# A change to a kernel

A Trainium2 kernel in raw Bass. Each change is traced through the code before it is run; then its result is given, and at the end why.

## The inputs

From the reference program:

~~~python
D_MODEL = 1024
BATCH = 1
SEQ = 1024
DEPTH = 1
DEC_BATCH = 1
DEC_SEQ = 64
PAST_LEN = 2048
CHUNK = 64
SB_HEADS = 16
SB_HEAD_DIM = 64
SB_WIDTH = SB_HEADS * SB_HEAD_DIM
SB_BLOCK = 128
GM_GROUPS = 8
GM_GROUP_DIM = 128
GM_WIDTH = GM_GROUPS * GM_GROUP_DIM
GM_CHUNK = 128
D_FF = 2816
CONV_WIDTH = 3
EPS = 1e-6
IN_WIDTH = 2 * GM_WIDTH + 3 * SB_WIDTH
kernel_name = "hybrid_stream_gmlp_stickbreak_convffn"
_drawn_inputs = setup_inputs
def setup_inputs(seed: int = 0) -> dict:
    key = jax.random.key(seed)
    ks = jax.random.split(key, 32)
    f32 = jnp.float32
    def nrm(k, shape, scale):
        return jax.random.normal(k, shape, f32) * scale
    def gain(k, shape):
        return 1.0 + 0.02 * jax.random.normal(k, shape, f32)
    L = DEPTH
    return {
        "x_prompt": nrm(ks[0], (BATCH, SEQ, D_MODEL), 1.0),
        "x_sample": nrm(ks[1], (DEC_BATCH, DEC_SEQ, D_MODEL), 1.0),
        "cache_sb_k": nrm(ks[2], (L, DEC_BATCH, PAST_LEN, SB_HEADS, SB_HEAD_DIM), 1.0),
        "cache_sb_v": nrm(ks[3], (L, DEC_BATCH, PAST_LEN, SB_HEADS, SB_HEAD_DIM), 1.0),
        "state_ffn_conv": nrm(ks[4], (L, DEC_BATCH, CONV_WIDTH - 1, 2 * D_FF), 1.0),
        "g_pre_mix": gain(ks[5], (L, D_MODEL)),
        "w_in": nrm(ks[6], (L, D_MODEL, IN_WIDTH), D_MODEL ** -0.5),
        "ln_v_g": gain(ks[7], (L, GM_WIDTH)),
        "ln_v_b": nrm(ks[8], (L, GM_WIDTH), 0.02),
        "w_s": nrm(ks[9], (L, GM_GROUPS, GM_CHUNK, GM_CHUNK), 0.5 * GM_CHUNK ** -0.5),
        "b_s": gain(ks[10], (L, GM_GROUPS, GM_CHUNK)),
        "w_gate": nrm(ks[11], (L, D_MODEL, 2 * D_MODEL), D_MODEL ** -0.5),
        "b_gate": nrm(ks[12], (L, 2 * D_MODEL), 0.01),
        "w_branch_a": nrm(ks[13], (L, GM_WIDTH, D_MODEL), GM_WIDTH ** -0.5),
        "w_branch_b": nrm(ks[14], (L, SB_WIDTH, D_MODEL), SB_WIDTH ** -0.5),
        "w_o": nrm(ks[15], (L, D_MODEL, D_MODEL), D_MODEL ** -0.5),
        "g_post_mix": gain(ks[16], (L, D_MODEL)),
        "g_pre_ffn": gain(ks[17], (L, D_MODEL)),
        "w_up": nrm(ks[18], (L, D_MODEL, 2 * D_FF), D_MODEL ** -0.5),
        "w_conv": nrm(ks[19], (L, CONV_WIDTH, 2 * D_FF), CONV_WIDTH ** -0.5),
        "b_conv": nrm(ks[20], (L, 2 * D_FF), 0.02),
        "w_down": nrm(ks[21], (L, D_FF, D_MODEL), D_FF ** -0.5),
        "g_post_ffn": gain(ks[22], (L, D_MODEL)),
    }
def setup_inputs(seed=0):
    import zlib
    import numpy as np
    out = dict(_drawn_inputs(seed))
    spreads = {}
    factors = {'ln_v_g': 22.955,
     'ln_v_b': 24.162,
     'b_s': 5.163,
     'b_gate': 8.0,
     'g_post_mix': 3.481,
     'g_pre_ffn': 2.776,
     'b_conv': 3.462,
     'g_post_ffn': 49.63,
     'cache_sb_k': 3.872}
    for name, (base, spread) in spreads.items():
        noise = np.random.default_rng([zlib.crc32(name.encode()), seed]).standard_normal(out[name].shape)
        drawn = base * np.exp(spread * noise) if base else spread * noise
        out[name] = __import__('jax').numpy.asarray(drawn.astype(out[name].dtype))
    for name, factor in factors.items():
        out[name] = (out[name] * factor).astype(out[name].dtype)
    return out
~~~

## The kernel

This version passes the check below. Parts that the changes do not touch are left out, as marked.

~~~python
import itertools
from contextlib import ExitStack
import concourse.bass as bass
from concourse import mybir
from concourse.alu_op_type import AluOpType as ALU
ACT = mybir.ActivationFunctionType
F32 = mybir.dt.float32
F32R = mybir.dt.float32r
I32 = mybir.dt.int32
P = 128
D = 1024
KT = D // P
SEQ, DEC, PAST = 1024, 64, 2048
HEADS, DH = 16, 64
PAIRS = HEADS // 2
# ... lines 16 to 18 left out
GAP = 2
# ... lines 20 to 37 left out
        self.nc, self.at, self.end = nc, start, start + size
# ... lines 39 to 58 left out
    def __init__(self, eng, sem, start=0):
        self.eng, self.sem, self.n = eng, sem, start
# ... lines 61 to 64 left out
class Weights:
# ... lines 66 to 73 left out
        self.raw, self.hi, self.lo = buffers
        self.raw_ready = [s("raw_ready0"), s("raw_ready1")]
        self.split, self.passed = s("weights_split"), s("split_passed")
# ... lines 77 to 79 left out
        for sem in self.raw_ready:
            sp.sem_inc(sem, 16)
    def load(self, sp, n, parity, src, tiles):
        sp.wait_ge(self.split, n * 2 + 2)
        sp.dma_start(self.raw[:, parity, :].rearrange("p (k c) -> p k c", k=tiles), src).then_inc(self.raw_ready[parity], 16)
    def split_one(self, pool, n, uses, slot, parity):
        pool.wait_ge(self.raw_ready[parity], (uses + 1) * 16)
        hold(pool, self.passed)
        self.nc.gpsimd.tensor_scalar(self.hi[:, slot, :], self.raw[:, parity, :], 1.0, 0.0,
                                     ALU.mult, ALU.add).then_inc(self.split, 1)
        pool.wait_ge(self.split, n * 2 + (self.CREDIT + 1))
        self.nc.gpsimd.tensor_tensor(self.lo[:, slot, :], self.raw[:, parity, :],
                                     self.hi[:, slot, :].bitcast(F32), ALU.subtract).then_inc(self.split, 1)
# ... lines 93 to 112 left out
        last = eng.memset(a[:, :, GAP + SEQ:SCOL].bitcast(F32), 0.0)
# ... lines 114 to 117 left out
Q_FIRST = 5
# ... lines 119 to 129 left out
        self.yb = dram("yb_scratch", (KT, P, COLS))
# ... lines 131 to 134 left out
def build_layer(nc, a, o):
    base = (nc.sbuf_base + 63) // 64 * 64
    small = Place(nc, base, 3072)
# ... lines 138 to 156 left out
    ring = (w_raw, nc.alloc_sbuf_tensor_at("w_hi", [P, 3, SLOT], F32R, offset=hi_at),
            nc.alloc_sbuf_tensor_at("w_lo", [P, 3, SLOT], F32R, offset=lo_at))
# ... lines 159 to 168 left out
    with ExitStack() as whole:
        kept = Sems(nc, whole, "kept")
        with nc.psum_tensor("ps_open", [P, 512], F32) as ps_open:
            units = phase_project(nc, a, o, d, ident, par, hT, ring, kept, ps_open, wide_end, end - wide_end)
            units = phase_prompt_attention(nc, a, d, ident, par, hT, ring, kept, units, ps_open, ahead, spare(), narrow_end, end - narrow_end)
            units = phase_sample_attention(nc, a, d, ident, par, hT, yT, ring, over, kept, units, ps_open, ahead, spare(), narrow_end, end - narrow_end)
# ... lines 175 to 184 left out
def feature_part(nc, out, ring, slot, pair, chunk, first=0, count=3 * KT):
    c = slice(chunk * CH, (chunk + 1) * CH)
    for at in range(first, first + count):
# ... lines 188 to 191 left out
        last = nc.tensor.matmul(out[:, 0:CH], stat[:, slot, w], mov[:, k, c], start=(at == 0), stop=(at == 3 * KT - 1))
    return last
def phase_project(nc, a, o, d, ident, par, hT, weights, kept, ps_open, start, size):
    KINDS = "V" * KT + "K" * KT + "U" * KT + "B" * KT + "Q" * Q_FIRST
    FROM = {"U": 0, "V": D, "Q": 2 * D, "K": 3 * D, "B": 4 * D}
    NB = len(KINDS)
    U0, B0 = 2 * KT, 3 * KT
    SLOTS = 3
    WIDE = TILES * P
    w_in = a["w_in"][0].rearrange("(k p) c -> p k c", p=P)
# ... lines 202 to 216 left out
    units = {"gv_stored": 1}
    for b in range(2):
        units[f"hi_stored{b}"] = hi_units(NB + (NB + b) % 2)
        units[f"lo_stored{b}"] = lo_units(NB + (NB + b) % 2)
        units[f"tok_stored{b}"] = tok_units(3 * KT + (3 * KT + b) % 2)
    with ExitStack() as ctx:
        s = Sems(nc, ctx, "p1")
        f = Place(nc, start, size)
        ring = Weights(nc, s, weights)
# ... lines 226 to 229 left out
        hi = [f("p1_hi0", [P, WIDE]), f("p1_hi1", [P, WIDE])]
        lo = [f("p1_lo0", [P, WIDE]), f("p1_lo1", [P, WIDE])]
# ... lines 232 to 250 left out
        def line_of(n):
            return lo[0][:, 0:COLS] if n == 2 else line[n % 2][:, :]
        def tiles(buf):
            return buf[:].rearrange("p (m c) -> p m c", c=P)
        with nc.Block() as block:
            @block.sync
            def _(sp):
# ... lines 258 to 263 stand in the diff
                    h = splits_before(n)
                    if kind == "U":
                        sp.wait_ge(s("ya"), j + 1)
                        sp.dma_start(d.ya[j], hi[b][:, 0:COLS]).then_inc(kept(f"hi_stored{b}"), 16)
                    if kind in "QK":
                        sp.wait_ge(s("hi"), h + 1)
                        sp.dma_start((d.q_hi if kind == "Q" else d.k_hi)[j], hi[b][:, 0:COLS]).then_inc(kept(f"hi_stored{b}"), 16)
                        sp.wait_ge(s("lo"), h + 1)
                        sp.dma_start((d.q_lo if kind == "Q" else d.k_lo)[j], lo[b][:, 0:COLS]).then_inc(kept(f"lo_stored{b}"), 16)
# ... lines 273 to 278 left out
                    if kind == "B":
                        sp.wait_ge(s("hi"), h + 1)
                        sp.dma_start(d.v_hi[0:SEQ].rearrange("(m p) c -> p m c", p=P)[:, :, c],
                                     tiles(hi[b])[:, 0:TILES - 1, :]).then_inc(kept(f"hi_stored{b}"), 16)
                        sp.dma_start(d.v_hi[SEQ:SEQ + DEC, c], tiles(hi[b])[0:DEC, TILES - 1, :]).then_inc(kept(f"hi_stored{b}"), 16)
                        sp.wait_ge(s("lo"), h + 1)
                        sp.dma_start(d.v_lo[0:SEQ].rearrange("(m p) c -> p m c", p=P)[:, :, c],
                                     tiles(lo[b])[:, 0:TILES - 1, :]).then_inc(kept(f"lo_stored{b}"), 16)
                        sp.dma_start(d.v_lo[SEQ:SEQ + DEC, c], tiles(lo[b])[0:DEC, TILES - 1, :]).then_inc(kept(f"lo_stored{b}"), 16)
                for m in range(TILES):
                    src = a["x_prompt"][0, m * P:(m + 1) * P, :] if m < TILES - 1 else a["x_sample"][0]
                    sp.dma_start(x_tok[0:rows(m), m, :], src).then_inc(s(f"x_ready{m}"), 16)
                    if m == 0:
                        load(0)
                    if m == 2:
                        sp.dma_start(g_row[:, :], a["g_pre_mix"].to_broadcast([P, D])).then_inc(s("g_ready"), 16)
                    if m == 5:
                        load(1)
                load(2)
                sp.dma_start(ws[:], a["w_s"][0].rearrange("g t s -> t g s")).then_inc(s("ws_ready"), 16)
                load(3)
                sp.dma_start(lng[:, :], a["ln_v_g"].to_broadcast([P, D])).then_inc(s("ln_ready"), 16)
                sp.dma_start(lnb[:, :], a["ln_v_b"].to_broadcast([P, D])).then_inc(s("ln_ready"), 16)
                sp.dma_start(bs[:].rearrange("p g t -> p (g t)"),
                             a["b_s"].rearrange("o g t -> o (g t)").to_broadcast([P, GROUPS * P])).then_inc(s("bs_ready"), 16)
# ... lines 304 to 309 stand in the diff
                    if n >= 1:
                        store(n - 1)
                store(NB - 1)
            @block.gpsimd
            def _(pool):
                def low(n):
                    kind, b, h = KINDS[n], n % 2, splits_before(n)
                    pool.wait_ge(s("hi"), h + 1)
# ... lines 318 to 323 left out
                    nc.gpsimd.tensor_tensor(lo[b][:, 0:size].bitcast(F32R), src[:, 0:size], hi[b][:, 0:size],
                                            ALU.subtract).then_inc(s("lo"), 1)
# ... lines 326 to 330 left out
                for n in range(SLOTS):
                    ring.split_one(pool, n, n // 2, n, n % 2)
# ... lines 333 to 335 left out
                for n in range(NB):
                    if n >= 1 and KINDS[n - 1] in "QKB":
                        low(n - 1)
                    if n + SLOTS <= NB:
                        pool.wait_ge(s("group"), ENDS[n])
                        ring.split_one(pool, n + SLOTS, (n + SLOTS) // 2, n % SLOTS, (n + SLOTS) % 2)
# ... lines 342 to 498 left out
            def _(dve):
# ... lines 500 to 502 left out
                nc.vector.sem_inc(s("ss_zero"), 1)
# ... lines 504 to 511 left out
                for m0 in range(0, TILES, 3):
# ... lines 513 to 519 left out
                    for m in range(m0, m0 + 3):
                        r = rows(m)
                        nc.vector.scalar_tensor_tensor(out=x_tok[0:r, m, :], in0=x_tok[0:r, m, :], scalar=rstd[0:r, m:m + 1],
                                                       in1=g_row[0:r, :], op0=ALU.mult, op1=ALU.mult).then_inc(s("h_ready"), 1)
# ... lines 524 to 538 left out
                for m in range(TILES):
                    r = rows(m)
                    ch.step(nc.vector.scalar_tensor_tensor(out=v_tok[0:r, m, :], in0=v_tok[0:r, m, :], scalar=mv[0:r, m, 0:1],
                                                           in1=lng[0:r, :], op0=ALU.subtract, op1=ALU.mult))
                    nc.vector.scalar_tensor_tensor(out=v_tok[0:r, m, :], in0=v_tok[0:r, m, :], scalar=rstd[0:r, m:m + 1],
                                                   in1=lnb[0:r, :], op0=ALU.mult, op1=ALU.add).then_inc(s("v_normed"), 1)
                for g in range(GROUPS):
# ... lines 546 to 548 left out
                    if g < 2:
                        dve.wait_ge(s("lo"), splits_before(n - 2) + 1)
                    for t in range(3):
# ... lines 552 to 554 left out
                        count = 1 if t == 2 else 4
                        dst = hi[b][:, col(m):col(m) + count * size].rearrange("p (m c) -> p m c", c=size)
                        src = psA[:, t, 0:count * size].rearrange("p (m c) -> p m c", c=size)
                        bias = bs[:, g, 0:size].unsqueeze(1).to_broadcast([P, count, size])
                        nc.vector.tensor_tensor(dst, src, bias, ALU.add).then_inc(s("mix_taken"), 1)
                    dve.wait_ge(s("mix_taken"), 3 * g + 3)
                    dve.wait_ge(s("line"), ENDS[n])
                    nc.vector.tensor_tensor(hi[b][:, GAP:COLS], hi[b][:, GAP:COLS], line[b][:, GAP:COLS], ALU.mult).then_inc(s("ya"), 1)
                n, b = NB - 1, (NB - 1) % 2
                dve.wait_ge(s("hi"), splits_before(n) + 1)
                dve.wait_ge(kept(f"lo_stored{b}"), 16 * lo_units(n))
                dve.wait_ge(s("lo"), splits_before(n))
                nc.vector.tensor_tensor(lo[b][:, 0:COLS].bitcast(F32R), line[b][:, 0:COLS], hi[b][:, 0:COLS],
                                        ALU.subtract).then_inc(s("lo"), 1)
    return units
def gate_columns(g):
    return slice(g * P, g * P + P)
def phase_prompt_attention(nc, a, d, ident, par, hT, weights, kept, units, ps_open, ahead, small, start, size):
    QT = SEQ // P
    TURNS = (3, 0, 2, 1)
    PW = 4 * HEADS
    LEAD = 2
    SHARE = {3: (12, 12), 0: (16,), 2: (11, 11), 1: (10,)}
    QB = KT - Q_FIRST
    NQ = NCH * QB
# ... lines 580 to 585 stand in the diff
    k_past = a["cache_sb_k"][0, 0].rearrange("(n p) h e -> p n (h e)", p=P)
    def head(w):
        return w // 4
# ... lines 589 to 594 left out
    ZBEFORE = list(itertools.accumulate([0] + [len(parts(tile_of(b))) for b in range(2 * PW)]))
    UNITS = [(w, g) for w in range(PW) for g in range(1 if TURNS[w % 4] < 2 else 2)]
    LAST_UNIT = {w: k for k, (w, g) in enumerate(UNITS)}
    FIRST_UNIT = {w: LAST_UNIT[w] - (1 if TURNS[w % 4] >= 2 else 0) for w in range(PW)}
    def scored(k):
        w, g = UNITS[k]
        if w + LEAD >= PW:
# ... lines 602 to 607 left out
    def shared_out(total, units):
        weights = list(itertools.accumulate([0] + [share(k) for k in units]))
# ... lines 610 to 613 left out
    DBEFORE = list(itertools.accumulate([FIRST + BETWEEN] + COUNTS))
# ... lines 615 to 617 left out
    def blocks_ended(k):
        return DBEFORE[k] // (9 * KT) if k >= 0 else 0
    def gate_units(b):
        return len(range(b, NE - NQ, GST))
    with ExitStack() as ctx:
        s = Sems(nc, ctx, "p4")
        f = Place(nc, start, size)
        ring = Weights(nc, s, weights)
        raw_k, stage = ahead
        kT = f("p4_kT", [P, 2, 2, SEQ], F32R)
        f.at += 2 * COLS * 4
        qT = f("p4_qT", [P, 2, SEQ], F32R)
        v2 = f("p4_v", [P, 2, QT, 2, DH], F32R)
# ... lines 631 to 640 stand in the diff
               ctx.enter_context(nc.psum_tensor("p4_psD2", [P, 512], F32))]
        psZ = ctx.enter_context(nc.psum_tensor("p4_psZ", [P, 2, 512], F32))
        psT = ctx.enter_context(nc.psum_tensor("p4_psT", [P, 2, 4, P], F32))
        psY = ctx.enter_context(nc.psum_tensor("p4_psY", [P, 512], F32))
        def slot(n):
            return (n + 1) % 2
        with nc.Block() as block:
            @block.sync
            def _(sp):
                def load_kq(h):
                    b, p, at = h % 2, h // 2, DH * (h % 2)
                    if p >= Q_FIRST:
                        for half in range(2):
                            sp.wait_ge(s(f"q_stored{half}"), 32 * ((NCH * (p - Q_FIRST + 1) + 1 - half) // 2))
                    if h >= 2:
                        sp.wait_ge(s("z"), ZBEFORE[8 * (h - 1)])
                    for half in (slice(0, DH), slice(DH, P)):
                        sp.dma_start(kT[half, b, 0, :].bitcast(F32), d.k_hi[p, at:at + DH, GAP:GAP + SEQ]).then_inc(s(f"kq_ready{b}"), 16)
                        sp.dma_start(kT[half, b, 1, :].bitcast(F32), d.k_lo[p, at:at + DH, GAP:GAP + SEQ]).then_inc(s(f"kq_ready{b}"), 16)
                    sp.dma_start(qT[0:DH, b, :].bitcast(F32), d.q_hi[p, at:at + DH, GAP:GAP + SEQ]).then_inc(s(f"kq_ready{b}"), 16)
                    sp.dma_start(qT[DH:P, b, :].bitcast(F32), d.q_lo[p, at:at + DH, GAP:GAP + SEQ]).then_inc(s(f"kq_ready{b}"), 16)
                def load_v(h):
# ... lines 663 to 665 left out
                    for part, src in enumerate((d.v_hi, d.v_lo)):
                        rows_h = src[0:SEQ, h * DH:(h + 1) * DH].rearrange("(m p) c -> p m c", p=P)
                        sp.dma_start(v2[:, b, :, part, :].bitcast(F32), rows_h).then_inc(s(f"v_ready{b}"), 16)
                def load_w(n):
                    if n < QB:
# ... lines 671 to 680 stand in the diff
                        sp.wait_ge(s(f"q_stored{b}"), 32 * ((NQ + 1 - b) // 2))
                    sp.dma_start(stage[:, j, :], d.ya[j]).then_inc(kept(f"ya_ready{j}"), 16)
                def load_raw_k():
                    sp.wait_ge(s("z"), ZBEFORE[8 * (HEADS - 1)])
                    sp.dma_start(raw_k[:], k_past[:, :, 0:P]).then_inc(kept("raw_k_ahead"), 16)
                def store_q(e):
                    j, c, b = Q_FIRST + e // NCH, slice(e % NCH * CH, (e % NCH + 1) * CH), e % 2
# ... lines 688 to 691 left out
                def store_gate(e):
                    g, c, b = e // NCH - QB, e % NCH, (e - NQ) % GST
                    sp.wait_ge(s("emptied"), e + 1)
                    sp.dma_start((d.ga[g] if g < KT else d.gb[g - KT])[:, c * CH:(c + 1) * CH], gates[:, b, :]).then_inc(kept(f"gate_stored{b}"), 16)
                def store_y(w):
# ... lines 697 to 708 stand in the diff
                load_v(1)
                for k, (w, g) in enumerate(UNITS):
                    for e in range(groups_ended(k - 1), groups_ended(k)):
                        if e < NQ:
# ... lines 713 to 721 stand in the diff
                            load_w_ahead(n + 4)
                    if g == 0 and w >= 2:
# ... lines 724 to 737 left out
                for w in (PW - 2, PW - 1):
                    store_y(w)
            @block.gpsimd
            def _(pool):
                def weigh(b):
# ... lines 743 to 745 left out
                    nc.gpsimd.tensor_tensor(wt[:, b % 6, 0:n - 1], wt[:, b % 6, 0:n - 1], rest[:, b % 4, 1:n],
                                            ALU.mult).then_inc(s("weights"), 1)
# ... lines 748 to 754 stand in the diff
                    nc.gpsimd.tensor_tensor(stage[:, b, 2 * CH:3 * CH].bitcast(F32R), stage[:, b, 0:CH], stage[:, b, CH:2 * CH],
                                            ALU.subtract).then_inc(s("q_lo"), 1)
                ring.start_pool(pool, 1)
                nc.gpsimd.memset(plain[:], 0.0).then_inc(s("mask_made"), 1)
                pool.wait_ge(s("mask_made"), 1)
                nc.gpsimd.affine_select(out=plain[:, 1, :], in_=plain[:, 1, :], compare_op=ALU.is_gt, fill=MASKED, base=0,
                                        pattern=[[-1, P]], channel_multiplier=1).then_inc(s("mask_made"), 1)
                pool.wait_ge(s("mask_made"), 2)
# ... lines 763 to 768 stand in the diff
                for b in range(2 * LEAD):
# ... lines 770 to 781 stand in the diff
            def _(pe):
                def score(b, part):
# ... lines 784 to 797 left out
                    if masked:
                        at, which = (0, 0) if i % 4 == 0 else (i * P - c - P, 1)
                        last = nc.tensor.matmul(psZ[:, z % 2, at:at + 2 * P], unit_r[:], mask[:, which, :], start=False, stop=True)
# ... lines 801 to 829 left out
                def fill(at, count):
                    while count:
# ... lines 832 to 842 left out
                        at, count = at + now, count - now
                pe.wait_ge(kept("opened"), 1)
                pe.sem_inc(s("group"), 1)
                fill(PART, FIRST - PART)
                pe.wait_ge(s("mask_made"), 3)
# ... lines 848 to 852 left out
                for k in range(len(UNITS)):
                    turn(k)
                    pieces = [(b, part) for b in scored(k) for part in range(len(parts(tile_of(b))))]
                    at, count = DBEFORE[k], dense(k)
# ... lines 857 to 866 left out
                feature_part(nc, psD[NE % 3], ring, slot(DB), hT, 0).then_inc(kept("sample_opened"), 1)
            @block.scalar
            def _(act):
# ... lines 870 to 888 left out
                def gate(e):
# ... lines 890 to 892 left out
                    if e - NQ >= GST:
                        act.wait_ge(kept(f"gate_stored{b}"), 16 * ((e - NQ) // GST))
# ... lines 895 to 909 left out
                def y_low_rows(w):
# ... lines 911 to 913 left out
                    nc.scalar.activation(ytmp[:, :], psY[64:128, 0:2 * P], ACT.Copy).then_inc(s("y_low"), 1)
# ... lines 915 to 928 left out
                y_low_rows(PW - 1)
            @block.vector
            def _(dve):
                def scan(b):
# ... lines 933 to 936 left out
                    nc.vector.tensor_tensor_scan(src, src, src, 1.0, ALU.mult, ALU.bypass).then_inc(s("scanned"), 1)
                def split_lo(k):
                    w, g = UNITS[k]
                    for half in range(2):
                        n = min(4, tile_of(2 * w + half) + 1 - 4 * g)
                        q = slice(half * P, (half + 1) * P)
                        dve.wait_ge(s("aT_hi"), 2 * k + half + 1)
                        nc.vector.tensor_tensor(aT[:, k % 2, 0:n, 1, q], psT[:, half, 0:n, :],
# ... lines 945 to 953 stand in the diff
                    split_lo(k)
                    for b in scored(k):
                        scan(b)
# ... lines 957 to 963 stand in the diff
    TK = PT + 1
    HALF = 1024
# ... lines 966 to 971 left out
    LATE = 2 * KT - G_FIRST
    NG = NCH * LATE
    GB = LATE + KT
    NE = NCH * GB
    SWAP = LATE - 1
    LAST = GB - 1
    HALVES = 4
    GST = 4
# ... lines 980 to 1006 left out
        at = BEFORE[max(i, 0)]
# ... lines 1008 to 1011 left out
    def blocks_ended(i):
        return BEFORE[max(i, 0)] // (9 * KT)
# ... lines 1014 to 1017 left out
    with ExitStack() as ctx:
        s = Sems(nc, ctx, "p3")
        f = Place(nc, start, size)
        ring = Weights(nc, s, weights)
        across = Weights(nc, s, (weights[0], over[:, :, 0, :], over[:, :, 1, :]))
# ... lines 1023 to 1037 left out
        unit_r = small("p3_unit", [P, P], F32R)
        plain = small("p3_mask_plain", [P, 2, DEC])
        mask = small("p3_mask", [P, DEC], F32R)
        ytmp = small("p3_ytmp", [P, P])
        yb = small("p3_yb", [P, PAIRS, DEC])
# ... lines 1043 to 1045 left out
        psY = ctx.enter_context(nc.psum_tensor("p3_psY", [P, 512], F32))
        halves = (slice(0, DH), slice(DH, P))
        def slot(n):
            return n % 2
        def bank(e):
            if e == NG - 2:
                return psY
# ... lines 1053 to 1062 left out
        def ya_lows(eng, count):
            if count >= 1:
                eng.wait_ge(s("yaT_lo0"), (count + 1) // 2)
            if count >= 2:
                eng.wait_ge(s("yaT_lo1"), count // 2)
        with nc.Block() as block:
            @block.sync
            def _(sp):
# ... lines 1071 to 1089 left out
                    for part, src in enumerate((d.v_hi, d.v_lo)):
                        sp.dma_start(v2[0:DEC, PT, part, :].bitcast(F32), src[SEQ:SEQ + DEC, p * P:(p + 1) * P]).then_inc(s("new_v"), 16)
                def load_ya(j):
# ... lines 1093 to 1102 stand in the diff
                def load_gate(e):
                    sp.wait_ge(kept(f"ta_stored{e % GST}"), 16 * (e // GST))
                    n, c = e // NCH - LATE, e % NCH
                    sp.dma_start(gates[:, e % GST, :], d.ga[n][:, c * CH:(c + 1) * CH]).then_inc(s(f"gate_ready{e % GST}"), 16)
                def store_ta(e):
# ... lines 1108 to 1114 left out
                    sp.dma_start(dst[:, c * CH:(c + 1) * CH], gates[:, e % GST, :]).then_inc(kept(f"ta_stored{e % GST}"), 16)
                for name, count in units.items():
                    sp.wait_ge(kept(name), 16 * count)
                for sem in ring.raw_ready:
                    sp.sem_inc(sem, 16)
                sp.sem_inc(s("raw_k0"), 16)
# ... lines 1121 to 1126 left out
                load_w(2)
# ... lines 1128 to 1131 left out
                for i, (t, what) in enumerate(FLAT):
# ... lines 1133 to 1154 left out
                    for n in range(blocks_ended(i - 2), blocks_ended(i - 1)):
                        if n + 3 <= GB:
                            load_w(n + 3)
                        if n + 3 == GB + 1:
                            load_w_ahead(n + 3)
                for e in range(groups_ended(len(FLAT) - 2), NE):
                    store_ta(e)
            @block.gpsimd
            def _(pool):
# ... lines 1164 to 1170 stand in the diff
                        pool.wait_ge(s("av"), p)
                    else:
                        ya_lows(pool, IN_V)
                    nc.gpsimd.tensor_scalar(v2[:, 0:PT, 0, :], raw_v[:], 1.0, 0.0, ALU.mult, ALU.add).then_inc(s("v_split"), 1)
# ... lines 1175 to 1177 left out
                def weigh_high(p):
                    pool.wait_ge(s("scanned"), 2 * p + 1)
                    nc.gpsimd.tensor_tensor(wt[:, p % 2, HALF:KEYS - 1], wt[:, p % 2, HALF:KEYS - 1], rest[:, HALF + 1:KEYS],
                                            ALU.mult).then_inc(s("weights_high"), 1)
                def ya_lo(j):
                    pool.wait_ge(s("yaT_hi"), j + 1)
                    nc.gpsimd.tensor_tensor(yaT[1][:, j, :], ya_row(j), yaT[0][:, j, :].bitcast(F32),
                                            ALU.subtract).then_inc(s("yaT_lo0"), 1)
                ring.start_pool(pool, 1)
                nc.gpsimd.memset(plain[:], 0.0).then_inc(s("mask_made"), 1)
                pool.wait_ge(s("mask_made"), 1)
                for h in range(2):
                    nc.gpsimd.affine_select(out=plain[:, h, :], in_=plain[:, h, :], compare_op=ALU.is_gt, fill=MASKED, base=-DEC * h,
                                            pattern=[[-1, DEC]], channel_multiplier=1).then_inc(s("mask_made"), 1)
                pool.wait_ge(kept("w_ahead"), 16)
                split_w(1)
                for i, (t, what) in enumerate(FLAT):
# ... lines 1195 to 1200 left out
                            ya_lo(j)
                    for n in range(blocks_ended(i - 1), blocks_ended(i)):
                        if n + 2 < GB:
# ... lines 1204 to 1210 stand in the diff
                    p, n = t, ZN * t + g
                    if g == 0:
                        pe.wait_ge(s("lo"), last_of(p, "K"))
# ... lines 1214 to 1222 left out
                    if masked:
                        last = nc.tensor.matmul(psZ[:, n % 2, size - DEC:size], unit_r[:], mask[:], start=False, stop=True)
                    last.then_inc(s("z"), 1)
                def item(t, what):
                    n = NUMBER[(t, what)]
                    p = pair_of(t, what[0])
                    if n >= 3:
                        pe.wait_ge(s("lo"), n - 2)
# ... lines 1231 to 1242 left out
                def weighted_sum(p):
                    pe.wait_ge(s("lo"), last_of(p, "A"))
# ... lines 1245 to 1254 left out
                def fill(at, count):
                    while count:
                        e, first = at // PART, at % PART
                        n, c = e // NCH, e % NCH
                        if n == SWAP or n == LAST:
                            swap_part(at - 9 * KT * n, n)
                            at, count = at + 1, count - 1
# ... lines 1262 to 1277 left out
                        at, count = at + now, count - now
# ... lines 1279 to 1321 left out
            def _(act):
# ... lines 1323 to 1353 left out
                def gate(e):
# ... lines 1355 to 1357 left out
                    if e >= GST:
                        act.wait_ge(kept(f"ta_stored{e % GST}"), 16 * (e // GST))
# ... lines 1360 to 1368 left out
                def yb_hi(k):
# ... lines 1370 to 1374 left out
                    nc.scalar.activation(yaT[0][:, k, GAP:GAP + SEQ], yb_row(k), ACT.Copy).then_inc(s("yb_hi"), 1)
                for name, count in units.items():
                    act.wait_ge(kept(name), 16 * count)
# ... lines 1378 to 1394 left out
                nc.scalar.activation(yaT[0][:, :, SCOL:COLS], yb[:], ACT.Copy).then_inc(s("yb_hi"), 1)
            @block.vector
            def _(dve):
                def item(t, what):
                    n, g = NUMBER[(t, what)], int(what[1])
                    dve.wait_ge(s("hi"), n + 1)
                    if what[0] == "K":
                        c = slice(512 * g, 512 * g + 512)
                        nc.vector.tensor_tensor(kT_lo[:, c], psR[:, n % 3].rearrange("p t c -> p (t c)"), kT_hi[:, c].bitcast(F32),
                                                ALU.subtract).then_inc(s("lo"), 1)
# ... lines 1405 to 1408 left out
                    nc.vector.tensor_tensor(aT[0:r, k, 1, :], psR[0:r, n % 3, 0:k.stop - k.start, :], aT[0:r, k, 0, :].bitcast(F32),
                                            ALU.subtract).then_inc(s("lo"), 1)
                def scan_high(t):
                    dve.wait_ge(s("beta"), ZN * t + 3)
                    src = rest[:, KEYS - 1:HALF - 1:-1]
                    nc.vector.tensor_tensor_scan(src, src, src, 1.0, ALU.mult, ALU.bypass).then_inc(s("scanned"), 1)
                def scan_low(t):
# ... lines 1416 to 1418 left out
                    nc.vector.tensor_tensor_scan(src, src, src, 1.0, ALU.mult, ALU.bypass).then_inc(s("scanned"), 1)
                def weigh_low(t):
                    dve.wait_ge(s("scanned"), 2 * t + 2)
                    nc.vector.tensor_tensor(wt[:, t % 2, 0:HALF], wt[:, t % 2, 0:HALF], rest[:, 1:HALF + 1],
                                            ALU.mult).then_inc(s("weights_low"), 1)
                def gated(e):
                    dve.wait_ge(s("group"), e + 1)
                    dve.wait_ge(s(f"gate_ready{e % GST}"), 16 * (e // GST + 1 - first_gate(e % GST)))
                    nc.vector.tensor_tensor(gates[:, e % GST, :], bank(e)[:, 0:CH], gates[:, e % GST, :], ALU.mult).then_inc(s("ta"), 1)
                def y_sum(p):
                    dve.wait_ge(s("y_low"), p + 1)
                    for h in halves:
                        nc.vector.tensor_tensor(yb[h, p, :], psY[h, h], ytmp[h, h], ALU.add).then_inc(s("y"), 1)
                def yb_lo(k):
                    dve.wait_ge(s("yb_hi"), k + 1)
                    nc.vector.tensor_tensor(yaT[1][:, k, GAP:GAP + SEQ], yb_row(k), yaT[0][:, k, GAP:GAP + SEQ].bitcast(F32),
                                            ALU.subtract).then_inc(s("yb_lo"), 1)
                def ya_lo(j):
                    dve.wait_ge(s("yaT_hi"), j + 1)
                    nc.vector.tensor_tensor(yaT[1][:, j, :], ya_row(j), yaT[0][:, j, :].bitcast(F32),
                                            ALU.subtract).then_inc(s("yaT_lo1"), 1)
                nc.vector.memset(q_hi[:].bitcast(F32), 0.0)
                nc.vector.memset(q_lo[:].bitcast(F32), 0.0)
                nc.vector.tensor_copy(unit_r[:], ident[:])
                dve.wait_ge(s("mask_made"), 3)
                for n, h in enumerate(halves):
                    last = nc.vector.tensor_copy(mask[h, :], plain[h, n, :])
                last.then_inc(s("cleared"), 1)
                for i, (t, what) in enumerate(FLAT):
                    if what[0] == "A" and present(t, what) or what[0] == "K" and what != "K0" and present(t, what) and t:
# ... lines 1449 to 1474 left out
                nc.vector.tensor_tensor(yaT[1][:, :, SCOL:COLS], yb[:], yaT[0][:, :, SCOL:COLS].bitcast(F32),
                                        ALU.subtract).then_inc(s("yb_lo"), 1)
    return {f"ta_stored{b}": len(range(b, NE, GST)) for b in range(GST)}
def phase_merge(nc, a, d, ybT, mgT, next_raw, raw, o_raw, over, kept, units, ps_open, start, size):
# ... lines 1479 to 1484 left out
    with ExitStack() as ctx:
        s = Sems(nc, ctx, "p6")
        f = Place(nc, start, size)
        ring = Weights(nc, s, (raw, over[:, :, 0, :], over[:, :, 1, :]))
        f.at += 2 * SLOT * 4
        ta = f("p6_ta", [P, BANKS, CH])
        f.at = start + 8 * SLOT * 4
# ... lines 1492 to 1495 left out
        def all_stored(eng):
            for name, count in units.items():
                eng.wait_ge(kept(name), 16 * count)
        with nc.Block() as block:
            @block.sync
            def _(sp):
                for n in range(FIRST, KT):
                    ring.load(sp, n - FIRST, n % 2, w_b[:, :, n * P:(n + 1) * P], KT)
                for n in (2, 3, 0, 1):
                    if n < 2:
                        sp.wait_ge(ring.split, 2 * (KT - FIRST) + ring.CREDIT - 2 + 2 * n)
                    sp.dma_start(o_raw[n].rearrange("p (k c) -> p k c", k=2), w_o[:, 2 * n:2 * n + 2, 0:512]).then_inc(kept(f"w_o_raw{n}"), 16)
            @block.gpsimd
            def _(pool):
# ... lines 1510 to 1518 stand in the diff
                        pool.wait_ge(s("product"), NCH * (n - SLOTS + 1))
                    ring.split_one(pool, n - FIRST, (n - FIRST) // 2, n % SLOTS, n % 2)
            @block.tensor
            def _(pe):
                pe.wait_ge(kept("merge_opened"), 1)
                pe.sem_inc(s("product"), 1)
                for q, (n, c) in enumerate(ORDER):
                    if q == 0:
                        continue
                    if c == 0 and n == 1:
                        pe.wait_ge(s("second_split"), 2)
# ... lines 1530 to 1535 left out
            def _(act):
# ... lines 1537 to 1546 left out
                act.wait_ge(s("second_split"), 2)
# ... lines 1548 to 1553 left out
            def _(dve):
                def lo(q):
# ... lines 1556 to 1559 left out
                for q in range(len(ORDER)):
# ... lines 1561 to 1563 left out
                    nc.vector.tensor_tensor(gb[:, b, :], bank(q)[:, 0:CH], gb[:, b, :], ALU.mult).then_inc(s("gated"), 1)
                    dve.wait_ge(s("gated"), q + 1)
                    dve.wait_ge(s(f"ta_ready{b}"), 16 * use)
                    nc.vector.tensor_tensor(ta[:, b, :], ta[:, b, :], gb[:, b, :], ALU.add).then_inc(s("merged"), 1)
# ... lines 1568 to 1570 left out
def phase_output(nc, a, ident, mgT, x2_dram, ffn_ring, w_raw, kept, early, ps_up, r0, r0_size, rf, rf_size):
# ... lines 1572 to 1577 left out
    with ExitStack() as ctx:
        s = Sems(nc, ctx, "p7")
        AHEAD, SLOT_BYTES = Weights.AHEAD, SLOT * 4
        next_raw, next_hi, next_lo = ffn_ring
# ... lines 1582 to 1599 left out
        with nc.Block() as block:
# ... lines 1601 to 1636 left out
            def _(pe):
                def product(m):
                    for c in range(2):
                        if m >= 2 and c == 0:
                            pe.wait_ge(s("y_scaled"), m - 1)
                        for k in range(KT):
                            slot, at = 4 * c + k // 2, (k % 2) * 512
# ... lines 1644 to 1686 left out
            def _(act):
                def hi(m):
# ... lines 1689 to 1718 left out
            def _(dve):
# ... lines 1720 to 1733 left out
                def lo(m):
# ... lines 1735 to 1759 left out
def phase_ffn(nc, a, o, ident, par, h2T, x2_dram, ffn_ring, early, ps_up, ffn_ring_end, r0, r0_size, rf, rf_size):
# ... lines 1761 to 1770 left out
    with ExitStack() as ctx:
# ... lines 1772 to 1774 left out
        ring = Weights(nc, s, ffn_ring)
# ... lines 1776 to 1809 left out
        with nc.Block() as block:
# ... lines 1811 to 1851 left out
            def _(pe):
                def up(f, b, kind):
                    ring.ready(pe, f * 3 + kind)
                    slot = 3 * b + kind
# ... lines 1856 to 1863 left out
                def down(f, b):
                    ring.ready(pe, f * 3 + 2)
                    pe.wait_ge(s("hid_lo"), f + 2)
                    slot = 3 * b + 2
# ... lines 1868 to 2155 left out
~~~

## The check

Each version is built for the chip and then run in the instruction-level simulator with its race detector on. The run must end, and the outputs must be finite and agree with the reference within bounds. A version can fail by a data race, a semaphore race, a deadlock, NaN or inf, wrong values, a read of memory that it has not written, or a refusal by the build. The simulator fills memory that was never written with NaN and refuses most reads of bytes that still belong to an earlier tile.

## Change 1, to the kernel above

~~~diff
--- before.py
+++ after.py
@@ -258,6 +258,11 @@
                 def load(n):
                     at = FROM[KINDS[n]] + (n % KT) * P if n < NB else FROM["Q"] + Q_FIRST * P
                     ring.load(sp, n, n % 2, w_in[:, :, at:at + P], KT)
+                def load_ahead(n):
+                    sp.wait_ge(ring.split, n * 2 + 2)
+                    at = FROM["Q"] + (Q_FIRST + 1) * P
+                    sp.dma_start(ring.raw[:, n % 2, :].rearrange("p (k c) -> p k c", k=KT),
+                                 w_in[:, :, at:at + P]).then_inc(kept("q_ahead"), 16)
                 def store(n):
                     kind, j, b = KINDS[n], n % KT, n % 2
                     c = slice(j * P, (j + 1) * P)
@@ -304,6 +309,8 @@
                 for n in range(NB):
                     if n + 4 <= NB:
                         load(n + 4)
+                    if n + 4 == NB + 1:
+                        load_ahead(n + 4)
                     if n == U0 + 2:
                         sp.wait_ge(s("v_normed"), TILES)
                         sp.dma_start(o["new_gmlp_v_sample"][0, 0], v_tok[0:DEC, TILES - 1, :]).then_inc(kept("gv_stored"), 16)
@@ -580,6 +587,7 @@
     DB = QB + G_FIRST
     NE = NCH * DB
     GST = 4
+    YST = 4
     FIRST, BETWEEN = 69, 48
     w_gate = a["w_gate"][0].rearrange("(k p) c -> p k c", p=P)
     w_in = a["w_in"][0].rearrange("(k p) c -> p k c", p=P)
@@ -631,10 +639,10 @@
         rest = f("p4_rest", [P, 4, SEQ])
         wt = f("p4_weights", [P, 6, SEQ])
         aT = f("p4_aT", [P, 2, 4, 2, 2 * P], F32R)
-        ytmp = small("p4_ytmp", [64, 2 * P])
+        ytmp = f("p4_ytmp", [64, 2 * P])
         gates = f("p4_gates", [P, GST, CH])
-        unit_r = small("p4_unit", [P, P], F32R)
-        yb = small("p4_yb", [64, 2, 2 * P])
+        unit_r = f("p4_unit", [P, P], F32R)
+        yb = small("p4_yb", [64, YST, 2 * P])
         mask = f("p4_mask", [P, 2, 2 * P], F32R)
         plain = f("p4_mask_plain", [P, 3, P])
         psD = [ps_open, ctx.enter_context(nc.psum_tensor("p4_psD1", [P, 512], F32)),
@@ -671,10 +679,10 @@
                         src = w_in[:, :, 2 * D + (Q_FIRST + n) * P:2 * D + (Q_FIRST + n + 1) * P]
                     else:
                         src = w_gate[:, :, gate_columns(n - QB)]
-                    ring.load(sp, n, n % 2, src, KT)
+                    ring.load(sp, n, (n + 1) % 2, src, KT)
                 def load_w_ahead(n):
                     sp.wait_ge(ring.split, n * 2 + 2)
-                    sp.dma_start(ring.raw[:, n % 2, :].rearrange("p (k c) -> p k c", k=KT),
+                    sp.dma_start(ring.raw[:, (n + 1) % 2, :].rearrange("p (k c) -> p k c", k=KT),
                                  w_gate[:, :, gate_columns(n - QB)]).then_inc(kept("w_ahead"), 16)
                 def load_ya(j):
                     for b in range(2):
@@ -697,12 +705,12 @@
                     h, i = head(w), couple(w)[0]
                     at = DH * (h % 2)
                     sp.wait_ge(s("y"), w + 1)
-                    sp.dma_start(d.yb[h // 2, at:at + DH, GAP + i * P:GAP + (i + 2) * P], yb[:, w % 2, :]).then_inc(kept(f"y_stored{w % 2}"), 16)
+                    sp.dma_start(d.yb[h // 2, at:at + DH, GAP + i * P:GAP + (i + 2) * P], yb[:, w % YST, :]).then_inc(kept(f"y_stored{w % YST}"), 16)
                 for name, count in units.items():
                     sp.wait_ge(kept(name), 16 * count)
-                sp.sem_inc(ring.raw_ready[0], 16)
+                for sem in ring.raw_ready:
+                    sp.sem_inc(sem, 16)
                 load_kq(0)
-                load_w(1)
                 load_v(0)
                 load_w(2)
                 load_kq(1)
@@ -713,9 +721,9 @@
                             store_q(e)
                         else:
                             store_gate(e)
-                    if k == 0:
+                    if k == 2:
                         load_w(3)
-                    for n in range(blocks_ended(k - 1), blocks_ended(k)):
+                    for n in range(blocks_ended(k - 3), blocks_ended(k - 2)):
                         if n + 4 <= DB:
                             load_w(n + 4)
                         if n + 4 == DB + 1:
@@ -748,7 +756,7 @@
                 def split(n):
                     if n >= 2:
                         pool.wait_ge(s("group"), NCH * (n - 1))
-                    ring.split_one(pool, n, n // 2, slot(n), n % 2)
+                    ring.split_one(pool, n, n // 2, slot(n), (n + 1) % 2)
                 def q_lo(e):
                     b = e % 2
                     pool.wait_ge(s("q_hi"), e + 1)
@@ -763,6 +771,7 @@
                 nc.gpsimd.tensor_scalar(mask[:, 0, :], plain[:, 1:3, :].rearrange("p a c -> p (a c)"), 1.0, 0.0, ALU.mult, ALU.add)
                 nc.gpsimd.tensor_scalar(mask[:, 1, :], plain[:, 0:2, :].rearrange("p a c -> p (a c)"), 1.0, 0.0, ALU.mult, ALU.add)
                 nc.gpsimd.tensor_scalar(unit_r[:], ident[:], 1.0, 0.0, ALU.mult, ALU.add).then_inc(s("mask_made"), 1)
+                pool.wait_ge(kept("q_ahead"), 16)
                 split(1)
                 for e in range(2):
                     q_lo(e)
@@ -770,12 +779,13 @@
                     weigh(b)
                     if b % 2:
                         q_lo(2 + b // 2)
+                split(2)
                 for k in range(len(UNITS)):
                     for e in range(groups_ended(k - 1) if k else groups_ended(0), min(groups_ended(k), NQ)):
                         q_lo(e)
                     for b in scored(k):
                         weigh(b)
-                    for n in range(blocks_ended(k) if k else 0, blocks_ended(k + 1)):
+                    for n in range(blocks_ended(k) if k else 1, blocks_ended(k + 1)):
                         if n + 2 <= DB:
                             split(n + 2)
             @block.tensor
@@ -945,9 +955,9 @@
                                                 aT[:, k % 2, 0:n, 0, q].bitcast(F32), ALU.subtract).then_inc(s("aT_lo"), 1)
                 def y_sum(w):
                     dve.wait_ge(s("y_low"), w + 1)
-                    if w >= 2:
-                        dve.wait_ge(kept(f"y_stored{w % 2}"), 16 * (w // 2))
-                    nc.vector.tensor_tensor(yb[:, w % 2, :], psY[0:64, 0:2 * P], ytmp[:, :], ALU.add).then_inc(s("y"), 1)
+                    if w >= YST:
+                        dve.wait_ge(kept(f"y_stored{w % YST}"), 16 * (w // YST))
+                    nc.vector.tensor_tensor(yb[:, w % YST, :], psY[0:64, 0:2 * P], ytmp[:, :], ALU.add).then_inc(s("y"), 1)
                 for b in range(2 * LEAD):
                     scan(b)
                 for k, (w, g) in enumerate(UNITS):
@@ -957,7 +967,7 @@
                     if g == 0 and w:
                         y_sum(w - 1)
                 y_sum(PW - 1)
-    return {**{f"gate_stored{b}": gate_units(b) for b in range(GST)}, **{f"y_stored{b}": PW // 2 for b in range(2)}}
+    return {**{f"gate_stored{b}": gate_units(b) for b in range(GST)}, **{f"y_stored{b}": PW // YST for b in range(YST)}}
 def phase_sample_attention(nc, a, d, ident, par, hT, yaT, weights, over, kept, units, ps_open, ahead, small, start, size):
     KEYS = PAST + DEC
     PT = PAST // P
@@ -1093,10 +1103,10 @@
                     sp.dma_start(ya_row(j), d.ya[j]).then_inc(s(f"ya_ready{j}"), 16)
                 def load_w(n):
                     src = w_a[:, :, (n - LATE) * P:(n - LATE + 1) * P] if n < GB else w_b[:, :, 0:P]
-                    ring.load(sp, n, (n + 1) % 2, src, KT)
+                    ring.load(sp, n, n % 2, src, KT)
                 def load_w_ahead(n):
                     sp.wait_ge(ring.split, n * 2 + 2)
-                    sp.dma_start(ring.raw[:, (n + 1) % 2, :].rearrange("p (k c) -> p k c", k=KT),
+                    sp.dma_start(ring.raw[:, n % 2, :].rearrange("p (k c) -> p k c", k=KT),
                                  w_b[:, :, P:2 * P]).then_inc(kept("w_b_ahead"), 16)
                 def load_yb(k):
                     sp.dma_start(yb_row(k), d.yb[k][:, GAP:GAP + SEQ]).then_inc(s(f"yb_ready{k}"), 16)
@@ -1164,7 +1174,7 @@
                 def split_w(n):
                     if n >= 2:
                         pool.wait_ge(s("group"), NCH * (n - 1))
-                    ring.split_one(pool, n, n // 2, slot(n), (n + 1) % 2)
+                    ring.split_one(pool, n, n // 2, slot(n), n % 2)
                 def split_v(p):
                     pool.wait_ge(s("raw_v"), 16 * p + 16)
                     if p:
@@ -1204,7 +1214,7 @@
                             split_w(n + 2)
                         if n + 2 == GB:
                             pool.wait_ge(s("weights_low"), PAIRS)
-                            across.split_one(pool, GB, GB // 2, 0, (GB + 1) % 2)
+                            across.split_one(pool, GB, GB // 2, 0, GB % 2)
             @block.tensor
             def _(pe):
                 def z(t, g):
@@ -1510,9 +1520,9 @@
                 ring.start_pool(pool)
                 pool.wait_ge(kept("w_b_ahead"), 16)
                 all_stored(pool)
-                nc.gpsimd.tensor_scalar(ring.hi[:, 1, :], next_raw[:, 0, :], 1.0, 0.0, ALU.mult, ALU.add).then_inc(s("second_split"), 1)
+                nc.gpsimd.tensor_scalar(ring.hi[:, 1, :], next_raw[:, 1, :], 1.0, 0.0, ALU.mult, ALU.add).then_inc(s("second_split"), 1)
                 pool.wait_ge(s("second_split"), 1)
-                nc.gpsimd.tensor_tensor(ring.lo[:, 1, :], next_raw[:, 0, :], ring.hi[:, 1, :].bitcast(F32),
+                nc.gpsimd.tensor_tensor(ring.lo[:, 1, :], next_raw[:, 1, :], ring.hi[:, 1, :].bitcast(F32),
                                         ALU.subtract).then_inc(s("second_split"), 1)
                 for n in range(FIRST, KT):
                     if n >= SLOTS:
~~~

### Trace

1. The diff, in order.
   - Phase 1 SP: new `load_ahead(38)` into `raw[:, 0]`, semaphore `kept("q_ahead")`.
   - Phase 4: `YST = 4`. `ytmp` and `unit_r` move from `small` to `f`, and `yb` grows to four slots in `small`.
   - Phase 4 ring: raw parity becomes `(n + 1) % 2`.
   - `store_y` and `y_sum` use `w % YST`, and the returned units `PW // YST`.
   - SP: both `raw_ready` semaphores are pre-raised, `load_w(1)` is gone, `load_w(3)` moves to k=2, and later loads lag two units more.
   - Pool: a `q_ahead` wait before `split(1)`, and `split(2)` ahead of the unit loop.
   - Phase 3 and merge: raw parity flips, and `next_raw[:, 1, :]` is read.

2. Phase 1 prefetch. KINDS has 8·4+5 = 37 entries, so NB=37. `load(37)` goes to raw[1] at n=33, and `load_ahead(38)` goes to raw[0] at n=34. Its wait is 38·2+2 = 78. By the `load` formula the credit is 4, so 78 = 4+2·37 means splits 0..36 are complete. Split 36 was the last reader of raw[0]. Split 37 reads raw[1]. Source column: Q_FIRST+1 = 6, which is phase 4's block 1. Right bytes, and the slot is free.

3. Phase 4 ring counts. Does any split pass on the wrong load?
   - n=1: parity 0, needs raw_ready[0] ≥ 16. The pre-raise supplies that, and the data itself is covered by `pool.wait_ge(kept("q_ahead"), 16)`.
   - n=2: parity 1, needs 32 = pre-raise + load 2.
   - n=3: parity 0, needs 32 = pre-raise + load 3.
   - n=4: parity 1, needs 48.
   - `load_w(2)` writes raw[1] after split ≥ 6, and raw[1] held block 37, split in phase 1. `load_w(3)` writes raw[0] after split ≥ 8, thus after `split(1)`, which waited for `q_ahead`.
   
   The counts agree.

4. Early `split(2)`: can Pool block? It waits group ≥ NCH. The q_lo(3) just before it needs group index 3 finished, so groups 0..2 are finished too. The removed first trip is `range(1, ...)`. DBEFORE[0] = 69+48 = 117 and 117//72 = 1, so block 0 has ended at k=0 and no repeat of `split(2)` can appear at k=1.

5. Delayed loads. SHARE gives about 12, 12, 16, 11, 11, 10 parts, so DBEFORE is near 117, 129, 141, 157. Block 1 ends at index 3, so Pool does `split(3)` near k=2. SP issues `load_w(3)` at k=2 and needs only split 1. At k=2, `blocks_ended(-1)=0` and `blocks_ended(0)=1` give `load_w(4)`, which waits 10 = split 2, already done. In the middle, load n+4 comes two units after block n ends, while split n+4 comes near the end of block n+2, about twelve units later. At the tail, k=95 reads blocks_ended(93), and block DB-3 ends 144 parts before the end, more than three units' worth. The exact COUNTS lines are left out, but no cycle shows.

6. Parities further on. The old phase 4 prefetch used (DB+1)%2 and was read as (1+1)%2 = 0, so DB is odd. The new one uses (DB+2)%2 = 1, read by `split_w(1)` as 1%2 = 1. DB = 3+G_FIRST makes G_FIRST even, so GB = 24-G_FIRST is even. Block GB goes to raw parity 0 and `across` reads GB%2 = 0. The prefetch goes to (GB+1)%2 = 1, and merge reads `next_raw[:, 1, :]`. Whether merge's `raw` or `o_raw` overlaps that half is in left-out lines.

7. Space. `small` was 1024+512+2048 = 3584 bytes and is now 64×4×256 fp32 = 4096 bytes per partition. `f` gains 1536. The size from `spare()` is left out, so no total can be formed. Engine operands keep their shapes, and 64-partition `yb` stays legal.

8. `yb` reuse inside phase 4. `y_sum(4)` waits y_stored0 ≥ 16, the store of w=0. `y_sum(63)` waits y_stored3 ≥ 16·15 = 240, the store of w=59. Each slot gets 64/4 = 16 stores, matching `PW // YST`. Reuse inside the phase is ordered.

9. Hand-over of `small` to phase 3. Both phases receive `spare()`. The printed allocations before were: phase 4 `ytmp` [0,1024), `unit_r` [1024,1536), `yb` [1536,3584). In phase 3, in printed order: `unit_r` [0,512), `plain` [512,1024), `mask` [1024,1280), `ytmp` [1280,1792), `yb` from 1792. The early writes of phase 3 thus fell on [0,1280), bytes no store was reading.
   After the change phase 4's `yb` takes [0,4096): slot 0 is [0,1024), slot 1 [1024,2048). Who waits for their last stores, w=60 and w=61? In phase 4 only `y_sum` waits on y_stored, and a `y_sum(64)` does not exist. In phase 3, SP and ACT run `for name, count in units.items()`.

10. Does Pool or DVE wait likewise? Pool begins with `ring.start_pool(pool, 1)`, then `nc.gpsimd.memset(plain[:], 0.0)`. Up to its last write to `plain`, the printed waits are only on `mask_made`. DVE does `nc.vector.tensor_copy(unit_r[:], ident[:])` with no wait before it, and its mask copy follows only `mask_made` ≥ 3. The memset overwrites [512,1024), which the store of w=60 reads, and `unit_r` overwrites [0,512). The mask copy touches slot 1, read by the store of w=61.
    Could the Block's end cover it? The kernel carries `units` across for exactly these outstanding stores, and the Trainium skill's DMA page says a kernel author's ordering is the full completion semaphore. Issue by SP or the end of its stream is not completion. The body of `start_pool` is left out, but its printed arguments name no y_stored semaphore. Nothing printed orders these writes with the stores.

11. `unit_r` in `f` at the start of phase 4 is written by Pool beside `mask` and `plain`, which were already there. Whether the shifted 1536 bytes meet a phase 1 store depends on left-out allocations. `ytmp` in `f` is written by ACT and read by DVE under `y_low`, unchanged.

12. Weighing. The ring parities, credits and delayed loads trace clean. The exposed place is the enlarged `yb` at the front of `small`: its last stores can be outstanding when phase 3's Pool and DVE overwrite it, with the waits only on SP and ACT. The values would probably survive, since those stores are issued earlier, so a race report is the likelier first failure than wrong numbers. The doubt left is the unseen layout from `spare()`. Forecast: a data race.

Verdict before the run: it fails with a data race (chance of passing: 32 in 100).

### Result

The version failed with a data race.

~~~text
RaceCondition: Single-core race (core 0)
WRITE(p3_mask_plain_12068) without proper synchronization with prior op READ(p4_yb_4936) that updates kept_y_stored0 to 256, but this WRITE only waited on kept_y_stored0 >= 240 since its last clear or decrement (16 increments before that are not counted). The prior op is SDMA packets on HWDGE queue of SP (qSPDynamicHW) engines 0,1,2,3,4,5,6,7,8,9,10,11,12,13,14,15 (#418 on engine 0).
Prior Instruction I-5398 :  SP DMACopy wait:S[p4_y]>=61 out=[dt.float32@yb_scratch_set+1049090:[[1092, 64], [1, 256]]] in=[dt.float32@p4_yb_4936_set:[[1024, 64], [1, 256]]] queue=qSPDynamicHW mode=Copy oob_is_err=True cce_op=AluOpType.bypass single_packet=False ant_dge_precooked=False  update:S[kept_y_stored0]+=16
Current Instruction I-12340 :  PL Memset out=[dt.float32@p3_mask_plain_12068_set:[[128, 128], [1, 128]]] mode=Const constant=0  update:S[p3_mask_made]++1
~~~

## Trying a fix

Steps 9 and 10 found it. The memset of `plain` counts y_stored0 only to 240 of 256, missing the w=60 store that waited `p4_y` ≥ 61. Pool gets the `units` waits; DVE gets them too, since its early `unit_r` copy, with no wait before it, enters `yb` slot 0.

~~~diff
--- before.py
+++ after.py
@@ -1195,4 +1195,6 @@
                                             ALU.subtract).then_inc(s("yaT_lo0"), 1)
                 ring.start_pool(pool, 1)
+                for name, count in units.items():
+                    pool.wait_ge(kept(name), 16 * count)
                 nc.gpsimd.memset(plain[:], 0.0).then_inc(s("mask_made"), 1)
                 pool.wait_ge(s("mask_made"), 1)
@@ -1448,4 +1450,6 @@
                     nc.vector.tensor_tensor(yaT[1][:, j, :], ya_row(j), yaT[0][:, j, :].bitcast(F32),
                                             ALU.subtract).then_inc(s("yaT_lo1"), 1)
+                for name, count in units.items():
+                    dve.wait_ge(kept(name), 16 * count)
                 nc.vector.memset(q_hi[:].bitcast(F32), 0.0)
                 nc.vector.memset(q_lo[:].bitcast(F32), 0.0)
~~~

Each y_stored reaches 16·16 = 256, and phase 4 issues every store in `units`, so the new waits end and order both engines' first writes after all its y and gate stores. The build accepted the space, and the report came from phase 3, so phase 4's start likely passed. The main risk is a second fault behind this one: merge now reads `next_raw[:, 1, :]`, whose neighbours are left out. A pass is more likely than not. Chance of passing: 82 in 100.

The patched version passed the check.

The pass confirms that waiting on `units` in Pool and DVE removes the reported race and ends; the patched version was not run on a chip. It cures the fault, with more order than the reported race needs: both queues also wait for the `gate_stored` counts and for `y_stored2` and `y_stored3`, whose slots lie above the early writes by the printed allocations, and the `q_hi` and `q_lo` memsets wait too, so their overlap with those last stores is given up. Whether those memsets meet the bytes of `gates`, which change 1 shifted in `f`, rests on left-out lines. Neither hunk was tested alone. All of change 1 is kept.

## Why change 1 failed

The deciding rule is on the Trainium skill's DMA page: data movement is known complete only at the full semaphore increment, so each engine that overwrites a store's source has to come after that count. Before the change, by the printed allocations, the early Pool and DVE writes ended at byte 1280, below `yb` at 1536. A chip is exposed too: a late store could send zeros, mask values or identity values to `yb_scratch`; how often is not run.

The trace in hindsight. Steps 9 and 10 decided it, and both hold. The result settles two doubts: the layout behind `spare()` does overlap, and `start_pool`, whose body is left out, brings no sufficient wait. Step 9 relied on left-out lines making no earlier `small` allocation in phase 3. Step 5 rested on left-out COUNTS, and steps 6 and 11 left overlaps open; the pass of the patched version reports no fault in any of them. Step 12's remark on surviving values is a guess, not run. The second exposure named in step 10, DVE's `unit_r` and mask copies, is likely real in the failing version; in the patched version both stand behind DVE's own waits on `units`.

To carry over. When a buffer with outstanding DMA stores is enlarged or moved inside a region that the next phase reuses, lay out both phases' allocations in bytes. Then check that every engine's write into the overlap is ordered after the full count of the stores that read those bytes, by its own wait or through another engine that has waited, and not only the writes of the engines that already run the hand-over loop.
